# A change to a kernel

A Trainium2 kernel in Tile. Each change is traced through the code before it is run; then its result is given, and at the end why.

## The inputs

From the reference program:

~~~python
D_MODEL = 1024
BATCH = 1
SEQ = 512
DEPTH = 1
DEC_BATCH = 8
DEC_SEQ = 8
PAST_LEN = 2048
PAGE_SIZE = 128
N_META = 16
DA_HEADS = 4
DA_HEAD_DIM = 64
DA_QK_WIDTH = DA_HEADS * 2 * DA_HEAD_DIM
DA_V_WIDTH = DA_HEADS * 2 * DA_HEAD_DIM
Q_BLOCK = 128
GDN_HEADS = 4
GDN_DK = 128
GDN_DV = 128
GDN_K_WIDTH = GDN_HEADS * GDN_DK
GDN_V_WIDTH = GDN_HEADS * GDN_DV
GDN_QKV_WIDTH = 2 * GDN_K_WIDTH + GDN_V_WIDTH
GDN_CONV = 4
GDN_CHUNK = 64
D_FF = 2816
FFN_CONV = 3
RMS_EPS = 1e-6
IN_WIDTHS = (DA_QK_WIDTH, DA_QK_WIDTH, DA_V_WIDTH, GDN_QKV_WIDTH, GDN_V_WIDTH, GDN_HEADS, GDN_HEADS, D_MODEL, D_MODEL)
D_IN = sum(IN_WIDTHS)
SPLIT_POINTS = tuple(int(s) for s in np.cumsum(IN_WIDTHS)[:-1])
kernel_name = 'hybrid_diffattn_gdn_convffn_step'
~~~

The reference program's inputs, by name, type and shape:

~~~text
x_prompt: float32 [1, 512, 1024]
x_sample: float32 [8, 8, 1024]
cache_k: float32 [1, 160, 128, 4, 2, 64]
cache_v: float32 [1, 160, 128, 4, 128]
page_table: int32 [8, 16]
state_gdn: float32 [1, 8, 4, 128, 128]
state_gdn_conv: float32 [1, 8, 3, 1536]
state_ffn_conv: float32 [1, 8, 2, 2816]
meta_tokens: float32 [16, 1024]
ln_mix_pre: float32 [1, 1024]
ln_mix_post: float32 [1, 1024]
ln_ffn_pre: float32 [1, 1024]
ln_ffn_post: float32 [1, 1024]
w_in: float32 [1, 1024, 5640]
da_lambda_q1: float32 [1, 64]
da_lambda_k1: float32 [1, 64]
da_lambda_q2: float32 [1, 64]
da_lambda_k2: float32 [1, 64]
da_subln: float32 [1, 128]
gdn_conv_w: float32 [1, 4, 1536]
gdn_a_log: float32 [1, 4]
gdn_dt_bias: float32 [1, 4]
gdn_norm: float32 [1, 128]
w_branch_a: float32 [1, 512, 1024]
w_branch_b: float32 [1, 512, 1024]
w_out: float32 [1, 1024, 1024]
w_ffn_in: float32 [1, 1024, 5632]
ffn_conv_w: float32 [1, 3, 2816]
ffn_conv_b: float32 [1, 2816]
w_down: float32 [1, 2816, 1024]
~~~

## The kernel

This version passes the check below. Parts that the changes do not touch are left out, as marked.

~~~python
import math
from contextlib import ExitStack
import numpy as np
import concourse.bass as bass
import concourse.tile as tile
from concourse import mybir
F32 = mybir.dt.float32
F32R = mybir.dt.float32r
I32 = mybir.dt.int32
AF = mybir.ActivationFunctionType
ALU = mybir.AluOpType
AX = mybir.AxisListType
PSUM = bass.MemoryType.PSUM
D = 1024
SEQ = 512
NM = 16
NB = 8
TS = 8
# ... lines 19 to 22 left out
DFF = 2816
NF = DFF // 128
D_IN = 5640
EPS = 1e-6
LAM_INIT = 0.8 - 0.6 * math.exp(-0.3 * 0)
NEG = -1e30
NS = NB * TS
NQ = SEQ + NS + 2
NT = SEQ + NS + NM
CS = SEQ
# ... lines 33 to 36 left out
CHUNKS = tuple((128 * c, 128) for c in range(4)) + ((CS, NS + NM),)
# ... lines 38 to 41 left out
LEVELS = {128: tuple(n for n in (8, 16, 32) if n >= BASE), NTL: tuple(n for n in (8,) if n >= BASE)}
_CONST = {}
def _lay_out_constants():
# ... lines 45 to 61 left out
    same = blk[:, None] == blk[None, :]
# ... lines 63 to 84 left out
    sm = np.zeros((128, 2 * NB - 1, TS))
# ... lines 86 to 88 left out
    c0, c1 = np.zeros((128, 1)), np.zeros((128, 1))
    m0, m1 = np.zeros((128, 1)), np.zeros((128, 1))
    for h in range(H):
        for m in range(2):
            for e in range(2):
                for q in range(TS):
                    r = 32 * h + 16 * e + TS * m + q
                    sm[r] = NEG
                    sm[r, NB - 1 + e, : q + 1] = 0.0
                    sel[r, e, TS * h + q] = 1.0
                    (c0, c1)[m][r] = 1.0
# ... lines 100 to 105 left out
    put("sample_mask", sm)
# ... lines 107 to 109 left out
    for name, a in (("c0", c0), ("c1", c1), ("m0", m0), ("m1", m1)):
# ... lines 111 to 113 left out
DELAY = (
    13.61, 3.59, 0.94, 0.6, 6.0, 1.52, 1.66, 1.43, 1.32, 1.05, 0.93, 0.17, 26.0, 0.69, 0.9, 0.77,
    0.09, 0.85, 0.38, 2.28, 0.14, 0.6, 0.74, 2.36, 6.91, 0.77, 1.4, 5.18, 1.38, 1.46, 12.26,
)
KEYS = 2
CUT_S = 832
CUT_O = 512
MAKE_W = 70.0
WRAW, WLO = 3, 4
LOADS_AHEAD = 5
NC = 290
PLAIN = 3
KT = 16
TAILS = 4
FINE = 8
MAIN_1 = 600.0
MAIN_2 = 1e9
REST_W = 165.0
class Body:
    BANKS = {"d": 2, "t": 3, "g": 2, "s": 1, "m": 1}
    def __init__(self, tc, ctx, a, o):
        self.tc, self.nc, self.ctx, self.a, self.o = tc, tc.nc, ctx, a, o
        self.n = 0
# ... lines 137 to 140 left out
    def pool(self, stack, name, bufs=1, space=None, side=None):
        kw = {"reuse_waits": "tile"}
        if space is not None:
            kw["space"] = space
        if side is not None:
            kw["side"] = side
        return stack.enter_context(self.tc.tile_pool(name=name, bufs=bufs, **kw))
    def t(self, pool, shape, tag, dt=F32, bufs=None):
        kw = {} if bufs is None else {"bufs": bufs}
        return pool.tile(list(shape), dt, tag=tag, name=self.name(tag), **kw)
# ... lines 151 to 153 left out
    def psd(self):
        self.turn = (self.turn + 1) % len(self.banks)
        return self.ps(self.banks[self.turn])
    def ps4(self, tag):
        return self.ps(tag).rearrange("p (k c) -> p k c", k=4)
# ... lines 159 to 161 left out
    def run(self):
        nc, ctx = self.nc, self.ctx
        self.cpool = self.pool(ctx, "cpool")
        self.wpool = self.pool(ctx, "wpool")
# ... lines 166 to 169 left out
        self.mhalf = self.t(self.cpool, [128, 32], "mhalf")
        nc.vector.memset(self.mhalf, -0.5)
        self.x2d = self.t(self.dram, [NQ, D], "x2d")
        self.psum = self.pool(ctx, "psum", space=PSUM)
        self.banks, self.turn = "d", 0
        with ExitStack() as sm:
            with ExitStack() as s1:
# ... lines 177 to 179 left out
                with ExitStack() as s2:
                    self.keep = self.pool(s2, "keep")
                    self.x = self.parts(self.pool(s2, "xpool"), "x", 8, HALF_T)
                    with ExitStack() as s:
                        first = self.embed(self.pool(s, "embed", 2, side="right"))
                    self.gproj = self.pool(s2, "gproj")
                    da = ExitStack()
                    dpool = self.pool(da, "da")
                    self.psum_m = self.pool(da, "psum_m", space=PSUM)
                    self.da_queries(dpool, first)
                    with ExitStack() as s:
                        tmp = self.pool(s, "gs", side="right")
                        self.gdn_scalars(tmp)
                        self.gdn_consts(tmp)
                    self.news = self.chain = self.spare = False
                    def main():
                        head = {}
                        yield from self.da_main(dpool, self.gdn_project(0, head))
                        da.close()
                        self.chain = True
                        self.psum_g = self.pool(ctx, "psum_g", space=PSUM)
                        with ExitStack() as s:
                            self.gpool = self.pool(s, "gpool")
                            yield from self.gdn(head)
                        yield from self.mix_parts(self.pool(s2, "mix"))
                    def rest():
                        with ExitStack() as s:
                            yield from self.sample_attention(self.pool(s, "sa", side="right"))
                        self.gates, self.gtpool = {}, self.pool(sm, "gates", side="right")
                        for i in range(16):
                            yield from self.gate(i)
                        while not self.spare:
                            yield None
                        yield from self.branch_a()
                    self.drain(self.merge((main(), lambda: MAIN_2 if self.chain else MAIN_1), (rest(), REST_W)))
                    self.banks = "ggsttdd"
                    swo = ExitStack()
                    wo0 = self.wout_tiles(self.pool(swo, "wo0", side="right"), 0)
                    self.mix(wo0)
            sf = ctx.enter_context(ExitStack())
            fx = self.pool(sf, "fx")
            self.f = {
                key: tuple(self.t(fx, [128, 4, NC], f"f{p}{key}", F32R) for p in ("hi", "lo")) for key in ("11", "12", "21", "22")
            }
            for key in ("12", "22"):
                for e in self.f[key]:
                    nc.scalar.copy(e[:, :, 32:34], self.c("zero").unsqueeze(2).to_broadcast([128, 4, 2]))
            with ExitStack() as s:
                firsts = self.out_proj(self.pool(s, "wout"), wo0, swo, sm)
            self.ffn_in(firsts, sf, self.pool(sm, "gx", side="right"))
            sf.close()
            with ExitStack() as s1:
                self.ffn_out(self.pool(s1, "gh"), self.pool(s1, "fo"), self.pool(s1, "w3"))
    def mm(self, out, lhsT, rhs, **kw):
        n = math.prod(rhs.shape[1:])
        self.work += (1.68e-3 if lhsT.dtype == F32 and lhsT.shape[1] > 32 else 0.42e-3) * n
        return self.nc.tensor.matmul(out, lhsT, rhs, **kw).ins
    def drain(self, gen):
        for step in gen:
            if step is None:
                self.idle += 0.1
    def merge(self, *streams):
        live = [[g, total, 0.0, 0.0] for g, total in streams]
# ... lines 243 to 261 left out
    def load_w(self, src):
        n = src.shape[0] // 128
        raw = self.t(self.wpool, [128, 512], "wraw", bufs=WRAW)[:, : 128 * n].rearrange("p (k c) -> p k c", k=n)
        self.nc.sync.dma_start(raw, src.rearrange("(k p) c -> p k c", p=128))
        return raw
    def split(self, hi, lo, raw, eng=None):
        self.nc.scalar.copy(hi, raw)
        (eng or self.nc.vector).tensor_tensor(out=lo, in0=raw, in1=hi.bitcast(F32), op=ALU.subtract)
    def raw_w(self, src, c0, k0=0, nk=8):
        return [
            self.load_w(src[128 * (k0 + k) : 128 * (k0 + min(k + 4, nk)), c0 : c0 + 128]) for k in range(0, nk, 4)
        ]
    def split_w(self, raws, pool=None, eng=None):
        his, los = [], []
        pool = pool or self.wpool
        hi = self.t(pool, [128, 8, 128], "whi", F32R, bufs=2 if pool is self.wpool else 3)
        for j, raw in enumerate(raws):
            n = raw.shape[1]
            lo = self.t(pool, [128, 4, 128], "wlo", F32R, bufs=WLO if pool is self.wpool else 6)
            self.split(hi[:, 4 * j : 4 * j + n], lo[:, :n], raw, eng)
            his += [hi[:, 4 * j + i] for i in range(n)]
            los += [lo[:, i] for i in range(n)]
        return his, los
    def weight(self, src, c0, k0=0, nk=8, pool=None):
        return self.split_w(self.raw_w(src, c0, k0, nk), pool)
    def parts(self, pool, tag, nk, halves):
        return [
            (c0, *(self.t(pool, [128, nk, c1 - c0], f"{tag}{p}{c0}", F32R) for p in ("hi", "lo"))) for c0, c1 in halves
        ]
    def part(self, x, c):
        c0, hi, lo = [e for e in x if e[0] <= c[0]][-1]
        return hi[:, :, c[0] - c0 : c[1] - c0], lo[:, :, c[0] - c0 : c[1] - c0]
    def project(self, ps, w, x, c):
        nc = self.nc
        hi, lo = w
# ... lines 297 to 311 left out
        hi, lo = w
# ... lines 313 to 321 left out
    def rsqrt(self, dst, src, scale, eps, rows, n):
        nc = self.nc
        nc.vector.tensor_scalar(dst, src, scale, eps, op0=ALU.mult, op1=ALU.add)
        nc.gpsimd.tensor_tensor(out=dst, in0=dst, in1=self.mhalf[:rows, :n], op=ALU.pow)
    def lifted(self, out, in0, in1, cut):
        self.nc.gpsimd.tensor_tensor(out=out[:, cut:], in0=in0[:, cut:], in1=in1[:, cut:], op=ALU.mult)
    def inverse_root(self, dst, src, scale, add, tmp):
        nc = self.nc
        v, w, half = tmp
        nc.vector.tensor_scalar(v, src, scale, add, op0=ALU.mult, op1=ALU.add)
        nc.scalar.activation(w, v, AF.Sqrt)
        nc.vector.tensor_scalar(half, src, -0.5 * scale, -0.5 * add, op0=ALU.mult, op1=ALU.add)
        nc.vector.reciprocal(dst, w)
# ... lines 335 to 352 left out
    def embed(self, pool):
        nc, a = self.nc, self.a
        with ExitStack() as stack:
            psum = self.pool(stack, "psum_e", space=PSUM)
            lnb = self.t(psum, [128, D], "lnb", bufs=1)
            row = self.t(pool, [1, D], "row", bufs=1)
# ... lines 359 to 363 left out
    def embedded(self, pool, lnb, row, ones):
        nc, a = self.nc, self.a
        xs, raws = [], []
        for i in range(5):
            rows = 128 if i < 4 else NTL
            x = self.t(pool, [128, D], "x", bufs=5)
# ... lines 370 to 376 left out
            if i in (1, 3):
                raws.append(self.raw_w(a["w_in"][0], C_Q + 128 * len(raws)))
        def square(i):
            x, rows = xs[i]
            junk = self.t(pool, [128, D], "junk", bufs=1)
            ss = self.t(self.small, [128, 1], "ss", bufs=4)
            nc.scalar.activation(junk[:rows], x[:rows], AF.Square, accum_out=ss[:rows])
            r[i] = self.t(self.small, [128, 1], "r", bufs=4)
            self.rsqrt(r[i][:rows], ss[:rows], 1.0 / D, EPS, rows, 1)
        def scale(i):
            x, rows = xs[i]
            y[i] = self.t(pool, [128, D], "xs", bufs=3)
# ... lines 389 to 396 left out
        def product(i, fine=FINE):
            out = []
            yield from self.dense_steps(w[i], self.x, HALF_Q[0], out, fine)
            first.append((w[i], out))
        with self.tc.manual_schedule(engines=engines):
            for c in (0, 512, D):
                self.mm(lnb[:, c : c + 512] if c < D else self.ps("s"), ones, row[:, c % D : c % D + 512], start=True, stop=True)
# ... lines 404 to 412 left out
            self.drain(product(0))
# ... lines 414 to 418 left out
            steps = product(1, 4)
# ... lines 420 to 425 left out
    def to_transposed(self, xs, rows, hi, lo):
        for g in range(2):
            p = self.ps4("t")
# ... lines 429 to 431 left out
            self.split(hi[:, 4 * g : 4 * g + 4], lo[:, 4 * g : 4 * g + 4], p[:, :, :rows])
    def gdn_scalars(self, pool):
# ... lines 434 to 436 left out
        raw = self.t(pool, [128, 8, 8], "baw")
        nc.sync.dma_start(raw, w[:, C_BA : C_BA + 8].rearrange("(k p) c -> p k c", p=128))
# ... lines 439 to 442 left out
        hi = self.t(pool, [128, 8, 8], "bahi", F32R)
        lo = self.t(pool, [128, 8, 8], "balo", F32R)
        nc.vector.tensor_copy(hi, raw)
        nc.vector.tensor_tensor(out=lo, in0=raw, in1=hi.bitcast(F32), op=ALU.subtract)
# ... lines 447 to 452 left out
        for i, (c0, n) in enumerate(CHUNKS):
            self.transpose(p[:n, i, :], bat[:, c0 : c0 + n])
# ... lines 455 to 469 left out
        nc.gpsimd.tensor_tensor(
            out=sqb, in0=beta, in1=half, op=ALU.pow
# ... lines 472 to 484 left out
        w1 = tmp("gw1")
        nc.vector.tensor_scalar(w1, u, 1.0, None, op0=ALU.add)
        ln = tmp("gln")
        nc.scalar.activation(ln, w1, AF.Ln)
        d = tmp("gd")
        nc.vector.tensor_scalar(d, w1, -1.0, None, op0=ALU.add)
# ... lines 491 to 493 left out
        nc.vector.reciprocal(d, d)
# ... lines 495 to 600 left out
    def gdn_project(self, h, st):
# ... lines 602 to 606 left out
        st.update(q=q, kt=kt, vt=vt)
# ... lines 608 to 610 left out
        for part in (1, 0, 2):
            wt = self.weight(w, C_G + 512 * part + 128 * h)
# ... lines 613 to 622 left out
    def gdn_gate(self, h, z2):
        nc = self.nc
        wt = self.weight(self.a["w_in"][0], C_Z + 128 * h)
# ... lines 626 to 633 left out
    def gdn_chain(self, h, st):
# ... lines 635 to 661 left out
        rp = self.ps4("g")
# ... lines 663 to 675 left out
        ss = self.t(pool, [128, 2, 5], "gss")
        nc.vector.memset(ss, 1.0)
# ... lines 678 to 680 left out
        pk, pq, pv, pt = self.ps4("t"), self.ps4("t"), None, None
# ... lines 682 to 684 left out
        for i in range(4):
            nc.scalar.activation(junk, pk[:, i], AF.Square, accum_out=ss[:, 0, i : i + 1])
        for i in range(4):
            self.transpose(pq[:, i], q[:, 128 * i : 128 * i + 128])
            nc.scalar.activation(junk, pq[:, i], AF.Square, accum_out=ss[:, 1, i : i + 1])
        yield DELAY[2]
        pt = self.ps4("t")
# ... lines 692 to 694 left out
        for j in range(2):
            nc.scalar.activation(junk[:NTL], pt[:NTL, j], AF.Square, accum_out=ss[:NTL, j, 4:5])
        nc.vector.tensor_scalar(vn[:NTL, 4], pt[:NTL, 2], self.hsb[:NTL, 4, h : h + 1], None, op0=ALU.mult)
        yield DELAY[3]
        pv = self.ps4("t")
# ... lines 700 to 703 left out
        for e in range(2):
            self.rsqrt(rr[:, e], ss[:, e], 0.25, EPS, 128, 5)
# ... lines 706 to 718 left out
        p = self.ps4("t")
# ... lines 720 to 729 left out
        on = self.t(pool, [128, 5, 128], "on")
# ... lines 731 to 739 left out
        y, at = res["yt"], res["att"]
# ... lines 741 to 782 left out
        def states():
            for b4, vm in vms:
                hp = self.ps4("g")
# ... lines 786 to 820 left out
        self.rsqrt(f, so, 1.0 / 128, EPS, 128, 5)
# ... lines 822 to 828 left out
        p = self.ps4("t")
# ... lines 830 to 839 left out
    def gdn_base(self, kk, q, dec, res):
# ... lines 841 to 849 left out
        lt, at = dec["big_low"], dec["big_up"]
        def gram(rhs, m):
            gp = self.ps4("g")
# ... lines 853 to 892 left out
    def gdn_solve(self, res):
# ... lines 894 to 904 left out
        def product(out, lhsT, rhs):
            for i in range(4):
                self.mm(out[:, i], lhsT[:, i], rhs[:, i], start=True, stop=True)
# ... lines 908 to 917 left out
        cp = self.ps4("t")
# ... lines 919 to 924 left out
        for j, s in enumerate(LEVELS[128]):
            zp = self.ps4("g")[:, :, :w]
            product(zp, lm, c)
# ... lines 928 to 933 left out
            dp = self.ps4("g")[:, :, :w]
            product(dp, x, z)
# ... lines 936 to 944 left out
            tp = self.ps4("t")
# ... lines 946 to 952 left out
        zp = self.ps4("g")
# ... lines 954 to 957 left out
        tp = self.ps4("t")
# ... lines 959 to 962 left out
        dp = self.ps4("g")
# ... lines 964 to 996 left out
    def da_queries(self, pool, first):
# ... lines 998 to 1008 left out
        for h in range(H):
            wt, out = first[h] if h < len(first) else (self.weight(w, C_Q + 128 * h), [])
# ... lines 1011 to 1014 left out
            for m in range(2):
                r = slice(64 * m, 64 * m + 64)
                new = pb[r, CS - b0 : CM - b0].rearrange("p (i e t) -> p i e t", e=2, t=TS)
                for e in range(2):
                    c0 = 16 * e + 8 * m
                    nc.vector.tensor_scalar(
                        self.qb[r, :, h].rearrange("p (i e) c -> p i e c", e=2)[:, :, e, c0 : c0 + 8], new[:, :, e],
# ... lines 1022 to 1050 left out
    def da_keys(self, pool, h, res):
        nc, a, o = self.nc, self.a, self.o
        w = a["w_in"][0]
        for part, c0 in ((0, C_K), (1, C_V)):
            wt = self.weight(w, c0 + 128 * h)
# ... lines 1056 to 1068 left out
            p1 = self.ps4("t")
# ... lines 1070 to 1154 left out
    def prompt_attention(self, pool, h, st):
        nc = self.nc
        on = self.t(pool, [128, 4, 128], "on", bufs=1)
# ... lines 1158 to 1160 left out
        tp = self.ps4("t")
# ... lines 1162 to 1164 left out
    def prompt_rows(self, pool, h, st, on, order):
# ... lines 1166 to 1168 left out
        for i in order:
# ... lines 1170 to 1186 left out
            for s, mx in zip(pr, mxs):
                nm = self.t(self.keep, [128, 1], "nm", bufs=4)
                nc.vector.tensor_scalar(nm, mx[:, 1:2], -1.0, None, op0=ALU.mult)
                sm = self.t(self.keep, [128, 1], "sm", bufs=4)
                nc.scalar.activation(s[:, :n], s[:, :n], AF.Exp, bias=nm, accum_out=sm)
                rc = self.t(self.keep, [128, 1], "rc", bufs=4)
                nc.vector.reciprocal(rc, sm)
# ... lines 1194 to 1203 left out
            tp = self.ps4("t")
# ... lines 1205 to 1218 left out
    def head_norm(self, pool, on):
        nc = self.nc
        rows, nh = on.shape[0], on.shape[1]
        ss = self.t(self.keep, [128, 4], "hss", bufs=2)[:rows, :nh]
        junk = self.t(pool, [128, 128], "hjunk", bufs=1)
        for h in range(nh):
            nc.scalar.activation(junk[:rows], on[:, h], AF.Square, accum_out=ss[:, h : h + 1])
        self.rsqrt(ss, ss, 1.0 / 128, EPS, rows, nh)
        for h in range(nh):
            nc.vector.scalar_tensor_tensor(
                out=on[:, h], in0=on[:, h], scalar=ss[:, h : h + 1], in1=self.sub[:rows], op0=ALU.mult, op1=ALU.mult
            )
    def sample_attention(self, pool):
# ... lines 1232 to 1239 left out
        def entry(cache, i):
            tag = cache is ck, i // 4
            if tag not in entries:
                with ExitStack() as s:
# ... lines 1244 to 1258 left out
        for pr in range(NB // 2):
# ... lines 1260 to 1263 left out
            for g in range(4):
                sp = self.ps("s")
                for u in range(2):
                    kts = []
                    for e in range(2):
                        kp = pages(ck, [(2 * pr + e) * NPG + 4 * g + 2 * u + j for j in range(2)])
                        kt = self.t(pool, [128, H, 256], "KT", bufs=4)
                        for j in range(2):
                            tp = self.ps4("t")
# ... lines 1273 to 1295 left out
            c0 = TS * (NB - 1 - 2 * pr)
            self.score(S[:, PAST:], sp[:, :NS], self.c("sample_mask")[:, c0 : c0 + NS], -3e38, mx[:, 4:5])
# ... lines 1298 to 1312 left out
            for g in range(4):
                tp = self.ps4("t")
# ... lines 1315 to 1338 left out
            if pr % 2:
# ... lines 1340 to 1343 left out
                c0 = CS + 32 * (pr // 2)
                for h in range(H):
                    nc.vector.tensor_copy(
                        self.oa[:, h, c0 : c0 + 32].rearrange("p (b q) -> p b q", b=4),
                        tp[:, :128].rearrange("p (b h q) -> p b h q", b=4, h=H)[:, :, h],
                    )
    def soft(self, S, mx, kind):
# ... lines 1351 to 1353 left out
        sm = self.t(self.keep, [128, 1], "sm", bufs=4)
        nc.scalar.activation(S, S, AF.Exp, bias=nm, accum_out=sm)
        rs = self.t(self.keep, [128, 1], "rc", bufs=4)
        nc.vector.reciprocal(rs, sm)
# ... lines 1358 to 1360 left out
    def gate(self, i):
        m, j = divmod(i, 2)
        th = self.t(self.gtpool, [128, NQ], "gt", bufs=18)
        wt = self.weight(self.a["w_in"][0], self.GATES[j][0] + 128 * m)
# ... lines 1365 to 1371 left out
    def branch(self, m, j, x, half):
        th, p = self.gates[2 * m + j], self.psd()[:, : half[1] - half[0]]
        if half[0] == 0:
            self.wbranch = self.weight(self.a[self.GATES[j][1]][0], 128 * m, nk=4)
        whi, wlo = self.wbranch
        for h in range(H):
# ... lines 1378 to 1380 left out
            self.mm(p, wlo[h], xhi, start=False, stop=h == H - 1)
        th = th[:, half[0] : half[1]]
        self.nc.vector.scalar_tensor_tensor(out=th, in0=th, scalar=1.0, in1=p, op0=ALU.add, op1=ALU.mult)
    def branch_a(self):
        room = [(self.gproj, tag, n) for tag, n in (("kt", 1), ("vt", 1), ("pre", 2), ("pre", 2), ("cy", 1))]
        room += [(self.gproj, "q", 2), (self.gproj, "q", 2), (self.keep, "qb", 1)]
        x = []
        for h in range(H):
            hi, lo = (self.t(pool, [128, NQ], tag, F32R, bufs=n) for pool, tag, n in room[2 * h : 2 * h + 2])
            self.split(hi, lo, self.oa[:, h])
            x.append((hi, lo))
        yield 2.0
        for m in range(8):
            for half in HALF_Q:
                self.branch(m, 1, x, half)
                yield 0.0
    def mix_parts(self, pool):
        self.bparts = []
        for h in range(H):
            hi, lo = (self.t(pool, [128, NQ], f"b{part}{h}", F32R) for part in ("hi", "lo"))
            self.split(hi, lo, self.ob[:, h])
            self.bparts.append((hi, lo))
        yield 2.0
    def mix(self, wo0):
        nc = self.nc
        self.mixed = []
        for m in range(8):
            for half in HALF_Q:
                self.branch(m, 0, self.bparts, half)
            yb, ya = self.gates.pop(2 * m), self.gates.pop(2 * m + 1)
            nc.vector.tensor_tensor(out=ya, in0=ya, in1=yb, op=ALU.add)
            hi, lo = (self.t(self.gtpool, [128, NQ], "gt", F32R, bufs=18) for _ in range(2))
            self.split(hi, lo, ya)
            self.mixed.append((hi, lo))
            if 2 <= m < 6:
                self.load_wout(wo0, 0, m - 2)
    TILES = ((CS, NS + 2), (0, 128), (128, 128), (256, 128), (384, 128))
    def wout_tiles(self, pool, half):
        return tuple(self.t(pool, [128, 8, 512], f"ow{part}{half}", F32R) for part in ("hi", "lo"))
    def load_wout(self, wo, half, q):
        hi, lo = wo
        sl = slice(128 * q, 128 * q + 128)
        for k in (0, 4):
            raw = self.load_w(self.a["w_out"][0][128 * k : 128 * k + 512, 512 * half + 128 * q : 512 * half + 128 * q + 128])
            self.split(hi[:, k : k + 4, sl], lo[:, k : k + 4, sl], raw)
    def out_proj(self, pool, wo0, swo, sm):
        nc, a, f = self.nc, self.a, self.f
        wo = (wo0, self.wout_tiles(pool, 1))
        for q in range(4):
            self.load_wout(wo[1], 1, q)
        lnp = self.t(pool, [128, D], "lnpost")
        nc.scalar.dma_start(lnp, a["ln_mix_post"][0].partition_broadcast(128))
        lnf = self.t(pool, [128, D], "lnf")
        nc.scalar.dma_start(lnf, a["ln_ffn_pre"][0].partition_broadcast(128))
        ojunk = self.t(pool, [128, D], "ojunk", mybir.dt.bfloat16)
        ys, sums, ends = {}, {}, {}
        def product(i, g):
            c0, n = self.TILES[i]
            whi, wlo = wo[g]
            p = self.psd()
            for k in range(8):
                mh, ml = (e[:, c0 : c0 + n] for e in self.mixed[k])
                self.mm(p[:n], mh, whi[:, k], start=k == 0, stop=False)
                self.mm(p[:n], mh, wlo[:, k], start=False, stop=False)
                end = self.mm(p[:n], ml, whi[:, k], start=False, stop=k == 7)
            ends[i, g] = end
            if g == 0:
                ys[i] = self.t(pool, [128, D], "y", bufs=3)
                sums[i] = self.t(self.small, [128, 2], "oss", bufs=3)
            nc.scalar.activation(ojunk[:n, :512], p[:n], AF.Square, accum_out=sums[i][:n, g : g + 1])
            sl = slice(512 * g, 512 * g + 512)
            nc.vector.tensor_tensor(out=ys[i][:n, sl], in0=p[:n], in1=lnp[:n, sl], op=ALU.mult)
        def finish(i):
            c0, n = self.TILES[i]
            x = self.t(pool, [128, D], "xr", bufs=2)
            if i == 0:
                nc.sync.dma_start(x[0:64], a["x_sample"].rearrange("b t d -> (b t) d"))
                nc.sync.dma_start(x[64:66], a["meta_tokens"][14:16])
            else:
                nc.sync.dma_start(x, a["x_prompt"][0, c0 : c0 + 128])
            ss = sums.pop(i)
            s1 = self.t(self.small, [128, 1], "oss1", bufs=2)
            nc.vector.tensor_tensor(out=s1[:n], in0=ss[:n, 0:1], in1=ss[:n, 1:2], op=ALU.add)
            r = self.t(self.small, [128, 1], "or", bufs=2)
            self.rsqrt(r[:n], s1[:n], 1.0 / D, 4 * EPS, n, 1)
            xs = ys[i]
            self.scaled_sum(x[:n], xs[:n], r[:n], x[:n], CUT_S)
            nc.sync.dma_start(self.x2d[c0 : c0 + n], x[:n])
            s2 = self.t(self.small, [128, 1], "ss", bufs=4)
            nc.scalar.activation(ojunk[:n], x[:n], AF.Square, accum_out=s2[:n])
            self.lifted(xs[:n], x[:n], lnf[:n], CUT_O)
            r = self.t(self.small, [128, 1], "r", bufs=4)
            self.rsqrt(r[:n], s2[:n], 1.0 / D, EPS, n, 1)
            self.scaled(xs[:n], x[:n], r[:n], lnf[:n], CUT_O)
        def turn(i, end):
            n, xs, ps = self.TILES[i][1], ys.pop(i), []
            with self.tc.issue_after(end):
                for g in range(2):
                    p = self.ps4("t")
                    for k in range(4):
                        ch = 4 * g + k
                        self.transpose(p[:, k, :n], xs[:n, 128 * ch : 128 * ch + 128])
                    ps.append(p)
            c = 128 * ((i - 1) % 2) + 34
            c = slice(c, c + 128)
            def put():
                for g, p in enumerate(ps):
                    if i:
                        self.put_f(g, i > 2, c, p)
                    else:
                        self.put_f(g, 0, slice(32, 34), p[:, :, NS : NS + 2])
                        for half in range(2):
                            self.put_f(g, half, slice(0, 32), p[:, :, 32 * half : 32 * half + 32])
            if i < 4:
                put()
            def sums():
                r1, r2 = (r[:, :, c] for r in self.r12)
                h11, l11 = (e.bitcast(F32)[:, :, c] for e in f["11"])
                nc.vector.tensor_tensor(out=r1, in0=ps[0], in1=h11, op=ALU.subtract)
                nc.vector.tensor_tensor(out=r1, in0=r1, in1=l11, op=ALU.subtract)
                nc.vector.tensor_tensor(out=r2, in0=ps[1], in1=r1, op=ALU.subtract)
            return sums if i < 4 else (put, sums)
        def first(c0):
            w, ps = self.weight(a["w_ffn_in"][0], c0), self.psd()[:, :NC]
            return w, ps, self.plain(ps, w, 0)
        product(0, 0)
        n = self.TILES[0][1]
        warm = self.t(self.small, [128, 1], "oss1", bufs=2)
        nc.scalar.activation(warm[:n], sums[0][:n, 0:1], AF.Gelu_apprx_tanh)
        product(1, 0)
        product(2, 0)
        product(0, 1)
        finish(0)
        product(1, 1)
        finish(1)
        product(2, 1)
        finish(2)
        turn(0, ends[2, 1])
        product(3, 0)
        turn(1, ends[3, 0])
        product(4, 0)
        swo.close()
        self.ftpool = self.pool(sm, "ft", side="right")
        turn_consts = self.ffn_consts()
        self.r12 = [self.t(self.ftpool, [128, 4, NC], tag) for tag in ("fhit4", "flot4")]
        turn(2, ends[4, 0])
        product(3, 1)
        finish(3)
        product(4, 1)
        finish(4)
        g0 = first(DFF)
        turn(3, g0[2])()
        u0 = first(0)
# ... lines 1534 to 1542 stand in the diff
            xhi, xlo = (u[:, k % 4] for u in self.f[f"{k // 4 + 1}{half + 1}"])
            self.mm(ps, his[k], xhi, start=k == 0, stop=False)
            self.mm(ps, his[k], xlo, start=False, stop=False)
            end = self.mm(ps, los[k], xhi, start=False, stop=k == 7)
        return end
    def block_t(self, part, j):
        return self.t(self.ftpool, [128, 4, NC], f"f{part}t{j}", F32R)
    def put_f(self, g, half, c, p):
        hi, lo = self.f[f"{g + 1}{half + 1}"]
        self.split(hi[:, :, c], lo[:, :, c], p)
    def sums(self, gx):
# ... lines 1554 to 1583 left out
        for j, r in ((1, r1), (2, r2)):
            hi, lo = self.f[f"t{j}"] = tuple(self.block_t(p, j) for p in ("hi", "lo"))
            for e in range(2):
                ks = slice(2 * e, 2 * e + 2)
                self.split(hi[:, ks], lo[:, ks], r[:, ks])
            yield
        for j in (4, 3):
            hi, lo = self.f[f"t{j}"] = tuple(self.block_t(p, j) for p in ("hi", "lo"))
            for e in range(2):
                ks = slice(2 * e, 2 * e + 2)
                self.split(hi[:, ks], lo[:, ks], r34.pop(0))
        yield
    def ffn_consts(self):
        nc, a = self.nc, self.a
        self.fw = fw = self.t(self.gtpool, [128, NF, 20], "fw", bufs=1)
        rows = []
        for tag, k0, k1 in (("fhit1", 0, 9), ("flot1", 9, 18), ("fhit2", 18, NF)):
            t = self.t(self.ftpool, [128, 4 * NC], tag)[:, : 128 * (k1 - k0)]
# ... lines 1602 to 1606 left out
        def turn():
            p = self.ps("t")[:, : NF * 20].rearrange("p (k c) -> p k c", k=NF)
            for k in range(NF):
                self.transpose(p[:, k], rows[k])
            nc.vector.tensor_copy(fw, p)
        return turn
    def ffn_in(self, firsts, sf, gx):
        nc, a, o = self.nc, self.a, self.o
        w = a["w_ffn_in"][0]
        w7 = self.pool(sf, "w7")
        pool = self.pool(sf, "fi")
        gfs = [
            self.t(self.gtpool, [128, NQ], "gt", bufs=18) if m < 18 else None
# ... lines 1620 to 1625 left out
        def weights_g(st):
            hi, lo = self.split_w(st["raw"])
            st["11"], st["12"] = (hi[:4], lo[:4]), (hi[4:], lo[4:])
        def loads(m):
            st, raw = {"m": m}, []
            for k in (0, 512):
                t = self.t(w7, [128, 4, 128], "raw", bufs=4)
# ... lines 1633 to 1635 left out
                raw.append(t)
            st["rawu"] = raw
            st["raw"] = self.raw_w(w, DFF + 128 * m)
            return st
        def combine(st, key, x, y, op, eng=nc.gpsimd):
            t = self.t(w7, [128, 4, 128], "sw", bufs=3)
            eng.tensor_tensor(out=t, in0=x, in1=y, op=op)
            st["r" + key] = t
        def divide(st, key, src=None):
            hi, lo = (self.t(w7, [128, 4, 128], tag, F32R, bufs=n) for tag, n in (("hw", 6), ("lw", 6)))
            self.split(hi, lo, st["r" + key] if src is None else src)
            st[key] = four(hi, lo)
        def weights_s(st):
            (a11, a12), (a21, a22) = st["raw"], st["rawu"]
# ... lines 1650 to 1656 left out
        def product(ps, wt, x, first):
            hi, lo = wt
            xhi, xlo = x
            for k in range(4):
                kw = {} if first else {"skip_group_check": True}
                self.mm(ps, hi[k], xhi[:, k], start=first and k == 0, stop=False, **kw)
                self.mm(ps, hi[k], xlo[:, k], start=False, stop=False, **kw)
                self.mm(ps, lo[k], xhi[:, k], start=False, stop=k == 3, **kw)
# ... lines 1665 to 1668 left out
        def add_g(st, half, ps, t):
# ... lines 1670 to 1675 left out
            ss = lambda u: u[:, 0:32].rearrange("p (b t) -> p b t", b=4)
            nc.vector.tensor_tensor(out=sv[:, 4 * half : 4 * half + 4, 2:10], in0=ss(ps), in1=ss(t), op=ALU.add)
        def begin(st):
            st["pre"] = self.t(pool, [128, 514 + 80], "fpre", bufs=2)
        def p1(st):
            begin(st)
            st["A"] = self.ps("t")[:, :NC]
            product(st["A"], st["11"], f["11"], True)
            st["p1"] = saved(st["A"], "p1")
        def p2(st):
            ps = self.ps("d")[:, :NC]
            product(ps, st["12"], f["21"], True)
            add_g(st, 0, ps, st["p1"])
        def p3(st):
            product(st["C"], st["s4"], f["22"], False)
        def p5(st):
            st["C"] = self.ps("g")[:, :NC]
            product(st["C"], st["s1"], f["t1"], True)
            st["p5"] = saved(st["C"], "p5")
        def p6(st):
            product(st["A"], st["s2"], f["t2"], False)
# ... lines 1697 to 1730 left out
        def p7(st):
            product(st["A"], st["s3"], f["t3"], False)
            nc.vector.tensor_tensor(out=st["p5"], in0=st["A"], in1=st["p5"], op=ALU.add)
            times(nc.gpsimd, st, 1, st["p5"])
        def p4(st):
            product(st["A"], st["22"], f["t4"], False)
            times(nc.vector, st, 0, st["A"])
        def store():
# ... lines 1739 to 1742 left out
            self.transpose(tp[: 18 * n, :128], tails)
            rows = self.t(pool, [18 * TAILS, 128], "ftailT", bufs=1)
            nc.scalar.copy(rows[: 18 * n], tp[: 18 * n, :128])
            sl = slice(128 * m, 128 * (m + n))
            nc.gpsimd.dma_start(
                o["new_ffn_conv_prompt"][0, 0, :, sl].rearrange("r (m c) -> r m c", c=128), rows[0 : 2 * n]
            )
            nc.gpsimd.dma_start(
# ... lines 1751 to 1767 stand in the diff
            nc.scalar.copy(pre[:, 258 * half : 258 + 256 * half], ps[:, 32 + 2 * half :])
            nc.scalar.copy(
                sv[:, 4 * half : 4 * half + 4, 2:10], ps[:, 0:32].rearrange("p (b t) -> p b t", b=4)
            )
        def plain_g(st, half):
            if not half:
                st["wg"] = plain_w(DFF, st["m"])
                begin(st)
            ps = self.psd()[:, :NC]
            self.plain(ps, st["wg"], half)
# ... lines 1778 to 1784 stand in the diff
            return end
        def plain_end(st):
            for half in range(2):
                times(nc.vector, st, half, st.pop(("u", half)))
# ... lines 1789 to 1795 stand in the diff
        st["u", 0] = u
        plain_g(sts[1], 0)
        end = plain_u(sts[1], 0)
        more()
        sums = self.sums(gx)
        next(sums)
        with self.tc.issue_after(end):
            plain_g(st, 1)
            conv(st)
# ... lines 1805 to 1807 left out
        st = sts[1]
        with self.tc.issue_after(end):
# ... lines 1810 to 1815 left out
        for st in sts[2:]:
# ... lines 1817 to 1863 left out
    def divide_gf(self, m, hi=None):
        hi = self.room.pop(0) if hi is None else hi
        if m == 0:
            lo = self.room.pop(0)
        elif m <= 18:
            lo = self.t(self.gtpool, [128, NQ], "gt", F32R, bufs=18)[:, : SEQ + NS]
# ... lines 1870 to 1872 left out
        if m < 7:
            self.split(hi, lo, gf[:, : SEQ + NS])
        else:
            self.split(hi[:, :SEQ], lo[:, :SEQ], gf[:, :SEQ])
            self.split(self.gs[:, m, :NS], self.gs[:, m, NS:], gf[:, SEQ : SEQ + NS])
        self.ghi.append(hi)
        self.glo.append(lo)
    def ffn_out(self, gh, pool, w3):
# ... lines 1881 to 1883 left out
            if m < 7:
                for j, e in enumerate((self.ghi[m], self.glo[m])):
                    nc.scalar.copy(self.gs[:, m, NS * j : NS * j + NS], e.bitcast(F32)[:, SEQ : SEQ + NS])
            if 7 <= m < 14:
                self.divide_gf(m, self.t(gh, [128, SEQ + NS], f"gh{m}", F32R))
            if 14 <= m < NF:
                self.divide_gf(m)
        lnb = self.t(pool, [128, D], "lnfp")
        nc.scalar.dma_start(lnb, a["ln_ffn_post"][0].partition_broadcast(128))
        yn = self.t(pool, [128, 5, D], "yn")
        ss = self.t(pool, [128, 5, 4], "yss")
        nc.vector.memset(ss, 0.0)
        junk = self.t(pool, [128, 512], "yjunk", mybir.dt.bfloat16)
        x2s = {}
        def load(i):
            n, c0 = (128, 128 * i) if i < 4 else (NS, SEQ)
            x2s[i] = self.t(pool, [128, D], "x2", bufs=3)
            nc.sync.dma_start(x2s[i][:n], self.x2d[c0 : c0 + n])
        def weights(k0, nk, h, tile_pool=None):
            out = []
            for k in range(k0, k0 + nk, 2):
                w = tile_pool or self.wpool
                hi = self.t(w, [128, 8, 128], "whi", F32R, bufs=3 if tile_pool else 2)
                for e in range(2):
                    raw = self.t(self.wpool, [128, 512], "wraw", bufs=WRAW)
                    nc.sync.dma_start(raw, a["w_down"][0][128 * (k + e) : 128 * (k + e) + 128, 512 * h : 512 * h + 512])
                    lo = self.t(w, [128, 4, 128], "wlo", F32R, bufs=6 if tile_pool else WLO)
                    whi, wlo = hi[:, 4 * e : 4 * e + 4].rearrange("p j c -> p (j c)"), lo.rearrange("p j c -> p (j c)")
                    self.split(whi, wlo, raw)
                    out.append((whi, wlo))
            return out
        def product(p, k, i, w, c=slice(0, 512)):
            whi, wlo = (e[:, c] for e in w)
            first, last = k == 0, k == NF - 1
            if i == 4:
                self.mm(p, self.gs[:, k], whi, start=first, stop=False)
                self.mm(p, self.gs[:, k], wlo, start=False, stop=last)
                return
            t = slice(128 * i, 128 * i + 128)
            gh, gl = self.ghi[k][:, t], self.glo[k][:, t]
            self.mm(p, gh, whi, start=first, stop=False)
            self.mm(p, gh, wlo, start=False, stop=False)
            self.mm(p, gl, whi, start=False, stop=last)
        def take(p, i, c, col):
            n = 128 if i < 4 else NS
            if i == 4:
                other = self.t(self.wpool, [128, 512], "wraw", bufs=WRAW)[:NS]
                nc.scalar.copy(other, p[NS:])
                nc.vector.tensor_tensor(out=other, in0=p[:NS], in1=other, op=ALU.add)
                p = other
            nc.scalar.activation(junk[:n, : c.stop - c.start], p[:n], AF.Square, accum_out=ss[:n, i, col : col + 1])
            def times():
                nc.vector.tensor_tensor(out=yn[:n, i, c], in0=p[:n], in1=lnb[:n, c], op=ALU.mult)
            return times
        def known(i):
            s = self.t(self.small, [128, 1], "ss", bufs=4)
            nc.vector.tensor_reduce(s, ss[:, i, 0:2], axis=AX.X, op=ALU.add)
            nc.vector.tensor_scalar(s, s, 1.0 / D, EPS, op0=ALU.mult, op1=ALU.add)
            return s
        def finish(i, s, times):
            n = 128 if i < 4 else NS
            r = self.t(self.small, [128, 1], "r", bufs=4)
            nc.vector.scalar_tensor_tensor(
                out=r[:n], in0=ss[:n, i, 2:3], scalar=1.0 / D, in1=s[:n], op0=ALU.mult, op1=ALU.add
            )
            nc.gpsimd.tensor_tensor(out=r[:n], in0=r[:n], in1=self.mhalf[:n, :1], op=ALU.pow)
            times()
            dst = o["y_prompt"][0, 128 * i : 128 * i + 128] if i < 4 else o["y_sample"].rearrange("b t d -> (b t) d")
            for j in range(2):
                ds = slice(512 * j, 512 * j + 512)
                nc.vector.scalar_tensor_tensor(
                    out=yn[:n, i, ds], in0=yn[:n, i, ds], scalar=r[:n], in1=x2s[i][:n, ds], op0=ALU.mult, op1=ALU.add
                )
                (nc.sync if j else nc.scalar).dma_start(dst[:, ds], yn[:n, i, ds])
        order = (4, 0, 1, 2, 3)
        whole = slice(0, 512)
        banks = {i: self.ps(tag) for i, tag in zip(order, "dttdg")}
# ... lines 1961 to 1967 left out
        for k0 in range(0, NF, 2):
            ws, w2 = w2, []
            for k, w in enumerate(ws, k0):
                for i in order:
                    product(banks[i], k, i, w)
# ... lines 1973 to 1980 left out
        banks = {i: (self.ps(tag),) for i, tag in zip(order, "sgtd")}
        banks[3] = tuple(self.ps("t")[:, :256] for _ in range(2))
# ... lines 1983 to 1986 left out
        for k0 in range(0, KT, 2):
            for k, w in enumerate(weights(k0, 2, 1) if k0 else w2, k0):
                for i in order:
                    for p, c in zip(banks[i], cols[i]):
                        product(p, k, i, w, c)
        for i in order:
            for j, (p, c) in enumerate(zip(banks[i], cols[i])):
                for k, w in enumerate(rest, KT):
                    product(p, k, i, w, c)
# ... lines 1996 to 2006 left out
def body(tc, a, o):
    with ExitStack() as ctx:
        Body(tc, ctx, a, o).run()
_INS = [
# ... lines 2011 to 2013 left out
    "w_branch_b", "w_out", "w_ffn_in", "ffn_conv_w", "ffn_conv_b", "w_down",
]
_OUTS = [
    ("y_prompt", (1, SEQ, D)), ("y_sample", (NB, TS, D)),
# ... lines 2018 to 2023 left out
def kernel(**inputs):
# ... lines 2025 to 2037 left out
    return tuple(r.results[0][f"out_{name}"] for name, _ in _OUTS)
~~~

## The check

Each version is built for the chip and then run in the instruction-level simulator with its race detector on. The run must end, and the outputs must be finite and agree with the reference within bounds. A version can fail by a data race, a semaphore race, a deadlock, NaN or inf, wrong values, a read of memory that it has not written, or a refusal by the build. The simulator fills memory that was never written with NaN and refuses most reads of bytes that still belong to an earlier tile. Tile gives a tile its slot at its first write; tiles of one tag take their slots in the order in which the code first writes them, while other ready work may be reordered; a deadlock over slots is found when the kernel is built.

## Change 1, to the kernel above

~~~diff
--- before.py
+++ after.py
@@ -1534,9 +1534,15 @@
         w1 = [self.t(self.ftpool, [128, 8, 128], tag, F32R) for tag in ("fhit3", "flot3")]
         for k, raw in zip((0, 4), self.raw_w(a["w_ffn_in"][0], DFF + 128)):
             self.split(*(e[:, k : k + 4] for e in w1), raw)
+        hi, los = self.t(self.ftpool, [128, 8, 128], "flot2", F32R), []
+        for k, raw in zip((0, 4), self.raw_w(a["w_ffn_in"][0], 128)):
+            lo = self.t(self.wpool, [128, 4, 128], "wlo", F32R, bufs=WLO)
+            self.split(hi[:, k : k + 4], lo, raw)
+            los += [lo[:, j] for j in range(4)]
+        w1 = tuple([e[:, k] for k in range(8)] for e in w1), ([hi[:, k] for k in range(8)], los)
         with self.tc.issue_after(u0[2]):
             turn_consts()
-        return g0, u0, tuple([e[:, k] for k in range(8)] for e in w1), turn(4, u0[2])
+        return g0, u0, w1, turn(4, u0[2])
     def plain(self, ps, w, half):
         his, los = w
         for k in range(8):
@@ -1751,17 +1757,7 @@
                 o["new_ffn_conv_sample"][0, :, :, sl].rearrange("b j (m c) -> (b j) m c", c=128), rows[2 * n : 18 * n]
             )
         def plain_w(c0, m):
-            if m == 1 and c0:
-                return w1
-            if m != 1:
-                return self.weight(w, c0 + 128 * m)
-            his, los = [], []
-            for raw in self.raw_w(w, c0 + 128 * m):
-                hi, lo = (self.t(w7, [128, 4, 128], tag, F32R, bufs=n) for tag, n in (("hw", 6), ("lw", 6)))
-                self.split(hi, lo, raw)
-                his += [hi[:, k] for k in range(4)]
-                los += [lo[:, k] for k in range(4)]
-            return his, los
+            return w1[0 if c0 else 1] if m == 1 else self.weight(w, c0 + 128 * m)
         def copy_g(st, half, ps):
             pre = st["pre"]
             sv = pre[:, 514:].rearrange("p (b j) -> p b j", b=NB)
@@ -1778,7 +1774,7 @@
             copy_g(st, half, ps)
         def plain_u(st, half):
             if not half:
-                st["wu"] = st.get("wu") or plain_w(0, st["m"])
+                st["wu"] = plain_w(0, st["m"])
             ps = self.psd()[:, :NC]
             end = self.plain(ps, st["wu"], half)
             st["u", half] = ps
@@ -1789,7 +1785,6 @@
         sts, waiting = [{"m": m} for m in range(PLAIN)], []
         st = sts[0]
         (st["wg"], ps, _), (st["wu"], u, _), w1, (put, more) = firsts
-        sts[1]["wu"] = plain_w(0, 1)
         put()
         begin(st)
         copy_g(st, 0, ps)
~~~

### Trace

**1. The diff, hunk by hunk.**
- Hunk 1 (end of `out_proj`): the weights of the `u` half of block m=1 are now loaded here. `hi` is a `[128, 8, 128]` F32R tile in `ftpool`, tag `flot2`. The two `lo` tiles are `[128, 4, 128]` in `wpool`, tag `wlo`, `bufs=WLO`. Two `wraw` tiles feed them. `w1` becomes a pair: g weights at index 0, u weights at index 1.
- Hunk 2 (`plain_w`): for m=1 it returns `w1[0]` or `w1[1]`. The former build of these weights in `w7`, tags `hw` and `lw` (6 slots each), is gone.
- Hunk 3 (`plain_u`): `st["wu"]` comes from `plain_w(0, st["m"])` with no `st.get`.
- Hunk 4 (`ffn_in`): `sts[1]["wu"] = plain_w(0, 1)` is gone.

**2. Shapes, names and columns.** `raw_w(..., 128)` covers columns 128..255, which are the same ones that the old `raw_w(w, 0 + 128 * 1)` read. `nk=8` gives two raws of `[128, 4, 128]`. For k=0 `hi[:, 0:4]` and `lo` are written, and for k=4 `hi[:, 4:8]` and a second `lo`. `los` then has 8 entries, and the list of `hi[:, k]` has 8 entries.

Is the generator in the new `w1` line confused by rebinding? `for e in w1` evaluates the old two-tile list before the assignment. The parse is `tuple(...)`, then `([...], los)`, so `w1[0]` is a 2-tuple of lists and `w1[1]` is `(his, los)`. `plain` unpacks both. That closes.

Hunk 3: `plain_u(st, 0)` is not called for `sts[0]` in the printed part, because its `wu` comes from `firsts`. For `sts[1]` the call `end = plain_u(sts[1], 0)` picks `w1[1]`. That closes too.

**3. The tag `flot2`.** A `[128, 8, 128]` tile takes 8 * 128 * 4 = 4096 bytes per partition. `block_t` takes 4 * 290 * 4 = 4640 bytes under the same tag, so the slot does not grow. `ffn_consts` uses `fhit1`, `flot1` and `fhit2`, and `r12` uses `fhit4` and `flot4`, so nothing older holds `flot2`.

The next owner is `self.block_t("lo", 2)` in `sums`. It must wait for both halves of the m=1 `u` product. The second half stands in or near left-out lines 1810 to 1815, so its place relative to the generator cannot be fixed here. No finding rests on it.

**4. The tag `wlo` in `wpool`, counted.** `WRAW, WLO = 3, 4` gives four slots. The first writes near the end of `out_proj`, in code order:
- `g0 = first(DFF)` calls `self.weight`, then `split_w`, with one `lo` per raw: tiles L1 and L2.
- `u0 = first(0)`: tiles L3 and L4.
- the new loop: tiles L5 and L6.

`load_wout` splits directly into `ow` tiles and takes no `wlo`. With L1 to L4 live, all four slots are taken. L5 needs one of them to be released.

**5. Who still reads L1 and L2?** `first` issues `self.plain(ps, w, 0)`, which is half 0 only. The weights are handed on: `(st["wg"], ps, _), (st["wu"], u, _), w1, (put, more) = firsts` puts L1 and L2 into `sts[0]["wg"]`, and L3 and L4 into `sts[0]["wu"]`.

The next use of `wg` is `plain_g(st, 1)`, where `half` is 1. It skips the reload and runs `self.plain(ps, st["wg"], half)`. In `plain`, `self.mm(ps, los[k], xhi, start=False, stop=k == 7)` reads L1 for k=0..3 and L2 for k=4..7. So neither slot is free until the matmuls of `plain_g(sts[0], 1)` have run.

**6. Who still reads L3 and L4?** `plain_end` multiplies `st.pop(("u", half))` for both halves, so block 0 needs a half-1 `u` product with `st["wu"]`. No printed line between `firsts` and `end` makes that product. The printed lines there are `put()`, `begin(st)`, `copy_g(st, 0, ps)`, `st["u", 0] = u`, `plain_g(sts[1], 0)` and `end = plain_u(sts[1], 0)`. The call for block 0 half 1 is therefore later, in the left-out lines. Even if L3 and L4 were released early, step 7 shows whether L1 and L2 matter.

**7. Can `plain_g(sts[0], 1)` be brought forward to free L1 and L2?** The scheduler may reorder ready work, so code order alone does not block it. But the call stands in
`with self.tc.issue_after(end): plain_g(st, 1)`
and `end` is the return of `plain_u(sts[1], 0)`, its matmul at k=7: `end = self.mm(ps, los[k], xhi, ...)`. The block adds to every TensorE instruction in it an edge to `end`. After the change `los` of that product is `w1[1][1]`, so k=7 reads the last quarter of L6 and k=0..3 read L5.

The chain for L5 and L6, taken by a slot from {L1, L2}:
- `end` needs L6 written by `split`;
- the write needs a `wlo` slot;
- the slot of L1 or L2 needs the matmuls of `plain_g(sts[0], 1)`;
- those need `end` issued first.

That is a closed cycle unless both new tiles can use the slots of L3 and L4.

**8. Can L3 and L4 serve both L5 and L6?** That needs block 0's `u` half-1 product to run before `end`. Its place is in the left-out lines. The printed pattern is that block 0's remaining work begins in `with self.tc.issue_after(end):`. The left-out lines 1805-1807 directly follow `conv(st)` at that block's indentation or just below, so the same edge plausibly covers it, but this is not printed.

If it has the edge, nothing frees any of the four slots before `end`. If it lacks the edge, early release would need a psum bank from `psd` and the half-1 data from `put()`. `plain_g(sts[1], 0)`, `plain_u(sts[1], 0)` and `plain_g(sts[0], 1)` take their `psd` banks earlier in code. With tiles of one bank tag first written in code order, a `psd` tile for the later call cannot overtake one of `plain_g(sts[0], 1)` under the same tag, and that one waits for `end`. Only a turn of `self.banks` with another tag could escape.

**9. The old form against the same edge.** Formerly L5 and L6 did not exist. The weights went to `lw` in `w7` with 6 slots, which no printed line has filled before that point. `end` then depended on its own loads, and `plain_g(sts[0], 1)` could follow it. The removed `w7` allocation was what kept `end` clear of the four `wlo` slots.

**10. Remaining places.** `wraw`: each raw is released by its own `split`, so three slots rotate. The ScalarE copy and the VectorE subtract work on SBUF F32R and F32 exactly as in `split_w`, so the new operands are of a legal kind. `turn_consts()` under `issue_after(u0[2])` reads `fhit1`, `flot1` and `fhit2`, which are untouched. The third block's `plain_w` takes further `wlo` tiles behind L6 and only queues behind it.

**11. Weighing.** Values, columns and the `flot2` size hold. The dominating fault is the `wlo` count: four slots held by block 0's g and u weights, two more tiles wanted before `end`, and the release of the held ones ordered after `end`. It does not depend on timing. The single reservation is the unseen place of block 0's second `u` product. The forecast is that the build finds a deadlock over slots.

Verdict before the run: it deadlocks (chance of passing: 4 in 100).

### Result

The version deadlocked.

~~~text
DeadlockException: Deadlock detected!
Tile wlo_1834_9855 (needed by I-9857, InstTensorTensor from kernel.py::269) is waiting for a slot of tag 'wlo' of pool 'wpool' (bufs=4); all of that tag's slots are held by wlo_1816_9756, wlo_1817_9759, wlo_1824_9809, wlo_1825_9812.
Tile wraw_1877_10146 (needed by I-10147, InstDMACopy from kernel.py::265) is waiting for a slot of tag 'wraw' of pool 'wpool' (bufs=3); all of that tag's slots are held by wraw_1832_9851, wraw_1833_9853, wraw_1876_10144.
Tile whi_1878_10148 (needed by I-10150, InstTensorCopy from kernel.py::268) is waiting for a slot of tag 'whi' of pool 'wpool' (bufs=2); all of that tag's slots are held by whi_1815_9755, whi_1823_9808.
Tile fpre_1881_10155 (needed by I-10210, InstTensorCopy from kernel.py::1707) is waiting for a slot of tag 'fpre' of pool 'fi' (bufs=2); all of that tag's slots are held by fpre_1857_9927, fpre_1858_9930.
Tile raw_1947_10475 (needed by I-10476, InstDMACopy from kernel.py::1639) is waiting for a slot of tag 'raw' of pool 'w7' (bufs=4); all of that tag's slots are held by raw_1892_10283, raw_1893_10285, raw_1918_10350, raw_1919_10352.
Tile fhit3_1911_10324 (needed by I-10326, InstTensorCopy from kernel.py::268) is waiting for a slot of tag 'fhit3' of pool 'ft' (bufs=1); all of that tag's slots are held by fhit3_1827_9840.
Tile flot2_1875_10139 (needed by I-10141, InstTensorTensor from kernel.py::269) is waiting for a slot of tag 'flot2' of pool 'ft' (bufs=1); all of that tag's slots are held by flot2_1831_9850.
Tile flot4_1910_10319 (needed by I-10321, InstTensorTensor from kernel.py::269) is waiting for a slot of tag 'flot4' of pool 'ft' (bufs=1); all of that tag's slots are held by flot4_1798_9644.
If the tiles on a line above must be live at the same time, raise bufs= for their tag or give some of them another tag.
  line 2030, in kernel: with tile.TileContext(nc) as tc:
~~~

## Trying a fix

Steps 4 to 7 found this fault. The first message line has `wlo_1834_9855`, the new loop's second `lo`, waiting while `wlo_1816`, `wlo_1817`, `wlo_1824` and `wlo_1825` hold the four slots, so the first `lo` did get one. The repair must keep both low parts out of `wlo`.

~~~diff
--- before.py
+++ after.py
@@ -1535,10 +1535,8 @@
         for k, raw in zip((0, 4), self.raw_w(a["w_ffn_in"][0], DFF + 128)):
             self.split(*(e[:, k : k + 4] for e in w1), raw)
-        hi, los = self.t(self.ftpool, [128, 8, 128], "flot2", F32R), []
+        hi, lo = (self.t(self.ftpool, [128, 8, 128], tag, F32R) for tag in ("flot2", "fhit2"))
         for k, raw in zip((0, 4), self.raw_w(a["w_ffn_in"][0], 128)):
-            lo = self.t(self.wpool, [128, 4, 128], "wlo", F32R, bufs=WLO)
-            self.split(hi[:, k : k + 4], lo, raw)
-            los += [lo[:, j] for j in range(4)]
-        w1 = tuple([e[:, k] for k in range(8)] for e in w1), ([hi[:, k] for k in range(8)], los)
+            self.split(hi[:, k : k + 4], lo[:, k : k + 4], raw)
+        w1 = tuple(tuple([e[:, k] for k in range(8)] for e in pair) for pair in (w1, (hi, lo)))
         with self.tc.issue_after(u0[2]):
             turn_consts()
~~~

The new weights take no `wlo` slot, so `end` no longer waits for `plain_g(sts[0], 1)`. Their 4096 bytes fit the 4640 of `fhit2`. That slot is first held by the rows of `ffn_consts`, which `turn_consts` releases after `u0[2]`, and neither needs the new tile. The later `block_t` for j=2 must wait for both `u` halves of m=1, as it already does for `flot2`. The remaining risk is an unseen order in the left-out lines, and it looks small. Chance of passing: 86 in 100.

The patched version passed the check.

The patched version passed, which confirms that the cycle is gone; it was not run on a chip. The patch cures the fault. The splits of the low parts may come later than the change meant: the `fhit2` tile likely waits for `turn_consts`, as unseen lines fill `rows`. The try misreads wlo_1834 as "the new loop's second `lo`": after wraw_1832 and wraw_1833 it is the first, and neither got a slot. That the repair "must keep both low parts out of `wlo`" is too strong: another cure may be more slots, space permitting.

## Why change 1 failed

The rule is the slot count of the code: a tile waits until a slot of its tag is released, and here the last reader of a held slot is ordered by `issue_after` behind a product that needs the waiting tile. The slot report in the message bears the count out.

Before the change these weights used `lw` in `w7`, with 6 slots, which kept `end` clear of the `wlo` tiles.

On a chip. The build stops while the instructions are being ordered, so no program exists and nothing reaches a chip.

The trace in hindsight. The forecast was right, and by the real cause. Steps 4, 5 and 7 decided it.

Step 10 is false where it says of `wraw` "so three slots rotate". The splits of the two new low parts cannot finish, so wraw_1832 and wraw_1833 stay held, and wraw_1877 waits behind them and wraw_1876.

Steps 6 and 8 rested on left-out lines for block 0's second `u` product, and step 8 guessed at the bank tags. The message shows that wlo_1824 and wlo_1825 were still held at the stop, so that escape did not occur; which edge or bank kept them is not shown.

To carry over. When a weight load is moved ahead of products that still hold tiles of the same tag, count the live tiles against `bufs`, and check whether the last reader of a held slot is ordered by `issue_after` behind an instruction that needs the new tile.
